# A change to a kernel

A Trainium2 kernel in raw Bass. Each change is traced through the code before it is run; then its result is given, and at the end why.

## The inputs

From the reference program:

~~~python
D_MODEL = 2048
BATCH = 1
SEQ = 256
DEPTH = 1
ATT_HEAD_DIM = 128
ATT_HEADS_PER_GROUP = 8
DILATION_GROUPS = ((128, 1), (512, 4), (2048, 16))
N_ATT_GROUPS = len(DILATION_GROUPS)
ATT_GROUP_WIDTH = ATT_HEADS_PER_GROUP * ATT_HEAD_DIM
ROPE_DIM = ATT_HEAD_DIM // 4
ROPE_THETA = 500000.0
ATT_BLOCK = 128
RET_HEADS = 8
RET_QK_DIM = D_MODEL // 16
RET_V_DIM = 2 * RET_QK_DIM
RET_CHUNK = 128
RET_ROT_BASE = 10000.0
N_EXPERT_GROUPS = 4
EXPERTS_PER_GROUP = 8
N_EXPERTS = N_EXPERT_GROUPS * EXPERTS_PER_GROUP
TOP_K = 2
EXPERT_HIDDEN = D_MODEL // 4
MOE_BLOCK = 128
ALPHA = (2.0 * DEPTH) ** 0.25
BETA = (8.0 * DEPTH) ** -0.25
LN_EPS = 1e-5
NEG_INF = -1e30
IN_SPLITS = (N_ATT_GROUPS * ATT_GROUP_WIDTH,) * 3 + (RET_HEADS * RET_QK_DIM,) * 2 + (RET_HEADS * RET_V_DIM,) * 2 + (D_MODEL,) * 2
IN_WIDTH = sum(IN_SPLITS)
kernel_name = "hybrid_dilated_attn_retention_hmoe_deepnorm"
_drawn_inputs = setup_inputs
def setup_inputs(seed: int = 0) -> dict:
    key = jax.random.key(seed)
    ks = jax.random.split(key, 17)
    f32 = jnp.float32
    L, D = DEPTH, D_MODEL
    nrm = lambda k, shape, scale: jax.random.normal(k, shape, f32) * scale
    return {
        "x": nrm(ks[0], (BATCH, SEQ, D), 1.0),
        "positions": jnp.broadcast_to(jnp.arange(SEQ, dtype=jnp.int32), (BATCH, SEQ)),
        "w_in": nrm(ks[1], (L, D, IN_WIDTH), D ** -0.5),
        "w_branch_attn": nrm(ks[2], (L, ATT_GROUP_WIDTH, D), ATT_GROUP_WIDTH ** -0.5),
        "w_branch_ret": nrm(ks[3], (L, RET_HEADS * RET_V_DIM, D), (RET_HEADS * RET_V_DIM) ** -0.5),
        "w_out": nrm(ks[4], (L, D, D), BETA * D ** -0.5),
        "ln1_scale": 1.0 + nrm(ks[5], (L, D), 0.02),
        "ln1_bias": nrm(ks[6], (L, D), 0.02),
        "w_group_router": nrm(ks[7], (L, D, N_EXPERT_GROUPS), D ** -0.5),
        "b_group_router": nrm(ks[8], (L, N_EXPERT_GROUPS), 0.01),
        "w_expert_router": nrm(ks[9], (L, N_EXPERT_GROUPS, D, EXPERTS_PER_GROUP), D ** -0.5),
        "b_expert_router": nrm(ks[10], (L, N_EXPERT_GROUPS, EXPERTS_PER_GROUP), 0.01),
        "w_expert_gate": nrm(ks[11], (L, N_EXPERTS, D, EXPERT_HIDDEN), D ** -0.5),
        "w_expert_up": nrm(ks[12], (L, N_EXPERTS, D, EXPERT_HIDDEN), D ** -0.5),
        "w_expert_down": nrm(ks[13], (L, N_EXPERTS, EXPERT_HIDDEN, D), BETA * EXPERT_HIDDEN ** -0.5),
        "ln2_scale": 1.0 + nrm(ks[14], (L, D), 0.02),
        "ln2_bias": nrm(ks[15], (L, D), 0.02),
    }
def setup_inputs(seed=0):
    import zlib
    import numpy as np
    out = dict(_drawn_inputs(seed))
    spreads = {}
    factors = {'b_group_router': 18.636, 'b_expert_router': 8.0, 'ln2_scale': 7.768, 'ln2_bias': 7.664}
    for name, (base, spread) in spreads.items():
        noise = np.random.default_rng([zlib.crc32(name.encode()), seed]).standard_normal(out[name].shape)
        drawn = base * np.exp(spread * noise) if base else spread * noise
        out[name] = __import__('jax').numpy.asarray(drawn.astype(out[name].dtype))
    for name, factor in factors.items():
        out[name] = (out[name] * factor).astype(out[name].dtype)
    return out
~~~

## The kernel

This version passes the check below. Parts that the changes do not touch are left out, as marked.

~~~python
import math
from contextlib import ExitStack
import numpy as np
import concourse.bass as bass
from concourse import mybir
F32 = mybir.dt.float32
F32R = mybir.dt.float32r
I32 = mybir.dt.int32
ALU = mybir.AluOpType
ACT = mybir.ActivationFunctionType
AX_X = mybir.AxisListType.X
P = 128
SEQ = 256
TOK = SEQ // P
D = 2048
KD = D // P
CH = 512
DH = 128
# ... lines 19 to 28 left out
HID = 512
KH = HID // P
ROWS = 32
QD = P // ROWS
QC = D // QD
ASSIGN = SEQ * 2
MORE = ASSIGN // ROWS
ALPHA = 2.0 ** 0.25
# ... lines 37 to 67 left out
READ = {c: TPC * c + TPC - 1 + LAG for c in range(NC)}
# ... lines 69 to 93 left out
KQ = 8
UNITS = 6
GU = 4
KB2 = KH // (UNITS - GU)
QS = KD // KQ
X_BANKS = 6
X_AFTER = ((0,), (1,), (2, 3), (4, 5), (6, 7))
ANGLES_AT, TRIG_AT, TABLES_AT = (4, 5, 6), 7, 8
PAIRS = 4
def place(kind, e):
    return 3 * e + (-1, 0, 4)[kind]
ORDER = sorted((place(kind, e), kind, e) for e in range(2 * PAIRS) for kind in range(3))
def loads_until(kind, k, parts):
    at = place(kind, k)
    return sum(1 for p, kd, _ in ORDER if p <= at and p % PAIRS == at % PAIRS and kd in parts)
LAST_PAIR = place(2, NE - 3) % PAIRS
MORE_PAIRS = (1, 2, 3)
ALL_LOADS = [[sum(1 for e in range(NE) for kind in range(3)
                  if (LAST_PAIR if (kind, e) == (2, NE - 1) else place(kind, e) % PAIRS) == q
                  and (c == 0 or kind < 2 or e >= NE - 2)) for c in range(2)] for q in range(PAIRS)]
EARLY = {14: (2, 0, 0), 30: (0, 0, 0)}
ROUTER_AT = (3, 4, 5, 6, 7, 8, 9)
WR_LOADS = 1 + NGRP + 2 * 2 + 2
Z_TURN = {11: 0, 18: 1, 26: 2}
# ... lines 118 to 124 stand in the diff
C_ID = 0
C_INV = C_ID + P
NI = ROT_A + ROT_R
C_FIRST = C_INV + NI
C_TRI = C_FIRST
C_QS = C_TRI + P
C_KS = C_QS + 2 * TOK * HH
C_MASK = C_KS + 2 * TOK * HH
C_END = C_MASK + KEYS
R_IOTA = 0
R_U = R_IOTA + ASSIGN
R_ONE = R_U + P
R_E = R_ONE + P
R_P = R_E + NE
R_ROW = R_P + 1
R_ID = R_ROW + 1
R_END = R_ID + P
def constants():
    t = np.arange(P)
    first = np.zeros((P, C_END), np.float32)
    col = C_MASK
    for tile in range(TOK):
        q = tile * P + t[:, None]
        k = np.arange((tile + 1) * P)[None, :]
        for window, dilation in GROUPS:
            ok = (k <= q) & (q - k <= window) & ((q - k) % dilation == 0)
            first[:, col:col + k.size] = np.where(ok, 0.0, NEG)
            col += k.size
    first[:, C_ID:C_ID + P] = np.eye(P)
    first[:, C_TRI:C_TRI + P] = t[:, None] <= t[None, :]
    inv_a = 500000.0 ** (-np.arange(0, 2 * ROT_A, 2) / (2 * ROT_A))
    inv_r = 10000.0 ** (-np.linspace(0.0, 1.0, ROT_R))
    first[:, C_INV:C_INV + NI] = np.concatenate([inv_a, inv_r])
    gamma = 1.0 - 2.0 ** (-5.0 - np.arange(HEADS))
    n = (np.arange(TOK)[None, :] * P + t[:, None]).astype(np.float64)
    for half in range(2):
        for tile in range(TOK):
            for h in range(HH):
                at = (half * TOK + tile) * HH + h
                g = gamma[half * HH + h]
                first[:, C_QS + at] = g ** n[:, tile]
                first[:, C_KS + at] = g ** -n[:, tile] * DH ** -0.5
    route = np.zeros((P, R_END), np.float32)
# ... lines 168 to 174 left out
    return first, route
def build(nc, x, positions, w_in, w_branch_attn, w_branch_ret, w_out, ln1_scale, ln1_bias,
# ... lines 177 to 185 left out
    XH = at("XH", 0, [KD, SEQ], F32R)
    XL = at("XL", 16, [KD, SEQ], F32R)
# ... lines 188 to 191 left out
    QT = at("QT", 96, [NG, HH, SEQ])
    KTT = at("KTT", 108, [NG, HH, SEQ])
    VA = at("VA", 120, [NG, TOK, CH])
    QRT = at("QRT", 132, [HH, SEQ])
    KRT = at("KRT", 136, [HH, SEQ])
    VR = at("VR", 140, [2, TOK, CH])
    GR = at("GR", 148, [2, TOK, CH])
    OT = at("OT", 156, [HEADS, SEQ])
    RT = at("RT", 164, [2 * HEADS, SEQ])
    NAT = at("NAT", 180, [TOK, CH])
    TH = at("TH", 184, [TOK, CH])
    SM = at("SM", 188, [KEYS])
# ... lines 204 to 207 left out
    ON = at("ON", 203.2, [TOK, DH])
# ... lines 209 to 215 left out
    RS = at("RS", 206.85, [TOK])
    EPS = at("EPS", 207.75, [TOK])
    BST = at("BST", 206.9, [TOK, 6])
    MV = at("MV", 206.95, [TOK, 2])
# ... lines 220 to 222 left out
    XN = at("XN", 96, [TOK, D])
# ... lines 224 to 229 left out
    RH = at("RH", 0, [2 * HEADS, SEQ], F32R)
    RL = at("RL", 16, [2 * HEADS, SEQ], F32R)
    OH = at("OH", 132, [HEADS, SEQ], F32R)
    OL = at("OL", 140, [HEADS, SEQ], F32R)
    MT = at("MT", 164, [KD, SEQ])
    MH = at("MH", 0, [KD, SEQ], F32R)
    ML = at("ML", 16, [KD, SEQ], F32R)
    Z = at("Z", 180, [TOK, D])
# ... lines 238 to 241 left out
    ZN = Z
    ZACC = at("ZACC", 0, [TOK, D])
    WT0 = [at(f"WT0_{c}", kb, [8 * CH]) for c, kb in enumerate((0, 24))]
    RC = at("RC", 196, [R_END])
# ... lines 246 to 253 left out
    SEL = at("SEL", 200.5, [TOK, ROWS])
# ... lines 255 to 258 left out
    OVER = at("OVER", 43, [NE, SEQ // ROWS - 1])
# ... lines 260 to 288 left out
    LATER = at("LATER", 41, [2, TOK, NE])
    AC = small("AC", [TOK, NE])
    CUM = small("CUM", [TOK, NE])
# ... lines 292 to 305 left out
    XE = at("XE", 16, [2, KD, ROWS])
# ... lines 307 to 309 left out
    HT = at("HT", 30, [KH, ROWS])
# ... lines 311 to 319 left out
    DIAG = at("DIAG", 40, [2, 2 * TOK, P])
    HIT = at("HIT", 40, [2, SEQ])
    HITW = at("HITW", 42, [2, SEQ])
    GS = at("GS", 31, [SEQ], F32R)
    YPR = at("YPR", 176, [2 * SEQ])
    WTR = at("WTR", 178, [2 * SEQ])
    BS2 = at("BS2", 199.75, [4, 6])
    MV2 = at("MV2", 200, [TOK, 2])
    VE2 = at("VE2", 200.1, [TOK])
    RSTD2 = at("RSTD2", 200.2, [TOK])
    PBASE = at("PBASE", 200.3, [1])
    WROW = at("WROW", 200.4, [1])
    WROWL = at("WROWL", 200.44, [1])
    GSL = at("GSL", 44, [SEQ], F32R)
    HTL = at("HTL", 45, [KH, ROWS])
    YHL = at("YHL", 16, [QC], F32R)
    YLL = at("YLL", 18, [QC], F32R)
    JUNK = at("JUNK", 128, [D])
    ZC = [at("ZC0", 136, [D]), at("ZC1", 16, [D])]
    SUMS = at("SUMS", 201.6, [TOK, 4])
    PS = ctx.enter_context(nc.psum_tensor("PS", [P, 8, CH], F32))
    S0, S1, S2, TB = 4, 5, 6, 7
    PL = 2 * P
    PST, PNS = 0, NE
    def sem(name):
        return ctx.enter_context(nc.semaphore(name))
    raw_landed = [sem(f"raw_landed{i}") for i in range(RING)]
# ... lines 347 to 353 stand in the diff
    nat_ready, rotated, g_used = sem("nat_ready"), sem("rotated"), sem("g_used")
    turned, turn_read = sem("turned"), sem("turn_read")
    scored, masked, exped = sem("scored"), sem("masked"), sem("exped")
    p_turned, pt_act, pt_dve, o_done, o_norm = (sem("p_turned"), sem("pt_act"), sem("pt_dve"),
                                                sem("o_done"), sem("o_norm"))
    r_scored, r_masked, r_done, r_stats, r_rstd, r_norm, r_turned, r_read = (
        sem("r_scored"), sem("r_masked"), sem("r_done"), sem("r_stats"), sem("r_rstd"),
        sem("r_norm"), sem("r_turned"), sem("r_read"))
    b_high, b_low, m_ready, m_turned, m_read = (sem("b_high"), sem("b_low"), sem("m_ready"),
                                                sem("m_turned"), sem("m_read"))
    y_read, xc_landed, z_done = sem("y_read"), sem("xc_landed"), sem("z_done")
    m_high, m_low = sem("m_high"), sem("m_low")
    rc_landed, wr_landed, ln_stats, ln_rstd, nmr_ready = (
        sem("rc_landed"), sem("wr_landed"), sem("ln_stats"), sem("ln_rstd"), sem("nmr_ready"))
    router_ready, cc_sums, cc_read, z3_done, zt_turned, zt_read, lg_sums = (
        sem("router_ready"), sem("cc_sums"), sem("cc_read"), sem("z3_done"), sem("zt_turned"), sem("zt_read"),
        sem("lg_sums"))
    z_norm = sem("z_norm")
    placed, diag_ready, row_sums, row_read = sem("placed"), sem("diag_ready"), sem("row_sums"), sem("row_read")
    g_max, g_exp, v_diff, v_exp, assigned, counted, val_ready, row_done, table_ready = (
        sem("g_max"), sem("g_exp"), sem("v_diff"), sem("v_exp"), sem("assigned"), sem("counted"),
        sem("val_ready"), sem("row_done"), sem("table_ready"))
    sel_ready, gathered, xg_stored, xe_turned, xe_stored = (sem("sel_ready"), sem("gathered"), sem("xg_stored"),
                                                            sem("xe_turned"), sem("xe_stored"))
    members, ranked, xe_first = sem("members"), sem("ranked"), sem("xe_first")
    w_landed = [[sem(f"w_landed{q}_{c}") for c in range(2)] for q in range(PAIRS)]
    gu_used, d_used, w_ready = sem("gu_used"), sem("d_used"), sem("w_ready")
    odd_copied, h_summed = sem("odd_copied"), sem("h_summed")
    tanh_done, h_ready, h_turned, ht_ready = sem("tanh_done"), sem("h_ready"), sem("h_turned"), sem("ht_ready")
    y_act, y_dve, g_ready, spread, added = (sem("y_act"), sem("y_dve"), sem("g_ready"),
                                            sem("spread"), sem("added"))
    t_landed = [sem(f"t_landed{c}") for c in range(2)]
    s1_landed, s2_landed, s1_spread, based, c_rstd, rows_done, stored = (
        sem("s1_landed"), sem("s2_landed"), sem("s1_spread"), sem("based"), sem("c_rstd"),
        sem("rows_done"), sem("stored"))
    a_steps, a_mean, a_stats, z_more, last_landed = (
        sem("a_steps"), sem("a_mean"), sem("a_stats"), sem("z_more"), sem("last_landed"))
    x_rows = x.rearrange("b (t p) d -> p (b t) d", p=P)
# ... lines 392 to 410 left out
        dve.wait_ge(hi_done, tile + 1)
        dve.tensor_tensor(WL[:, i % RING], RAW[:, i % RING], WH[:, i % RING].bitcast(F32),
                          ALU.subtract).then_inc(lo_done, 1)
    def multiply_tile(pe, tile, i, high, low, k0, bank, first, last):
        pe.wait_ge(lo_done, tile + RING + 1)
        for j in range(KT):
            for t in range(TOK):
                hs, ls = (s[:, k0 + j, t * P:(t + 1) * P] for s in (high, low))
                wh, wl = WH[:, i % RING, j], WL[:, i % RING, j]
                end = last and j == KT - 1
                pe.matmul(PS[:, bank + t], hs, wh, start=first and j == 0, stop=False)
                pe.matmul(PS[:, bank + t], hs, wl, start=False, stop=False)
                mm = pe.matmul(PS[:, bank + t], ls, wh, start=False, stop=end)
        mm.then_inc(tile_used, 1)
        return mm
    GU_BANK, HT_BANK, Y_BANK, XE_BANK, SPREAD = 0, 1, 2, 3, 4
    def gu_bank(item):
        return 6 if isinstance(item, int) and item == 0 else GU_BANK
    def xe_bank(item):
# ... lines 430 to 435 stand in the diff
        return SPREAD + 2 * n if t == 0 else 2 - 2 * n
    block = ctx.enter_context(nc.Block())
# ... lines 438 to 444 stand in the diff
        for half in range(2):
            for c, (_, _, col, step) in enumerate(CHUNKS):
                for i in range(TPC):
                    load_tile(sp, half * TILES + c * TPC + i, i,
                              w_in_k[:, KT * i:KT * i + KT, half * step + col:half * step + col + CH])
                    if half == 0 and c == 0:
                        if i < 4:
                            load_x(i)
                        if i == 3:
                            sp.dma_start(POSI[:], positions.rearrange("b (t p) -> p (b t)", p=P),
                                         allow_slow_non_contiguous=True).then_inc(pos_landed, 16)
                        if i == 5:
                            sp.dma_start(CST[:, C_FIRST:C_END], consts[:, C_FIRST:C_END]).then_inc(m_landed, 16)
        def load_block(kind, k, expert, c):
            q = place(kind, k) % PAIRS
            if kind == 2:
                src = down_w[:, expert, c, :]
            else:
                src = (gate_w, up_w)[c][:, bass.ds(expert, 1), kind, :].rearrange("p e n -> p (e n)")
# ... lines 464 to 477 left out
        def load_router(m):
# ... lines 479 to 483 left out
            elif m <= NGRP:
# ... lines 485 to 511 left out
        for n in range(OUT):
            j, i = divmod(n, TPC)
            load_tile(sp, T3 + n, n, w_o_k[:, KT * i:KT * i + KT, j * CH:(j + 1) * CH])
            if n == 12:
                sp.wait_ge(m_low, KD)
                sp.dma_start(XC[:], x_rows[:, :, 0:CH]).then_inc(xc_landed, 16)
            if i == TPC - 2 and j:
                sp.wait_ge(z_done, j)
                sp.dma_start(XC[:], x_rows[:, :, j * CH:(j + 1) * CH]).then_inc(xc_landed, 16)
# ... lines 521 to 564 left out
        sp.wait_ge(table_ready, 1)
        n_more = sp.value_load(ITAB[0:1, MORE:MORE + 1], min_val=0, max_val=MORE)
        with sp.If(n_more > 0):
            with sp.Fori(0, MORE) as i:
                with sp.If(i < n_more):
                    sp.wait_ge(d_used, i * 2 + (NE + 1) * 2)
                    expert = sp.value_load(ITAB[0:1, bass.ds(i, 1)], min_val=0, max_val=NE - 1)
                    for kind in range(2):
                        for c in range(2):
                            sp.dma_start(W[MORE_PAIRS[kind]][:, c], (gate_w, up_w)[c][:, bass.ds(expert, 1), kind, :]
                                         .rearrange("p e n -> p (e n)")).then_inc(w_landed[MORE_PAIRS[kind]][c], 16)
                    sp.dma_start(W[MORE_PAIRS[2]][:].rearrange("p u n -> p (u n)"), whole_down[:, bass.ds(expert, 1), :]
                                 .rearrange("p e d -> p (e d)")).then_inc(w_landed[MORE_PAIRS[2]][0], 16)
        for n, (t, c0, width) in enumerate(PIECES):
            sp.wait_ge(rows_done, n + 1)
            sp.dma_start(out_rows[:, t, c0:c0 + width], ZACC[:, t, c0:c0 + width]).then_inc(stored, 16)
        sp.wait_ge(stored, 16 * len(PIECES))
    @block.tensor
    def _(pe):
# ... lines 584 to 597 stand in the diff
            for k in (2 * b, 2 * b + 1):
                for t in range(TOK):
                    c0 = (k % 2) * SEQ + t * P
                    mm = pe.transpose(PS[:, 2 + b % X_BANKS, c0:c0 + P], XN[:, t, k * P:(k + 1) * P], ident)
# ... lines 602 to 607 stand in the diff
            else:
                pe.wait_ge(sums_read, half * NP + PLAIN.index(c) + 2)
        def att_scores(half, h):
            pe.wait_ge(turn_read, half * NT + turn_index("chunk", 2 * NG - 1, 1) + 2)
            if h:
                pe.wait_ge(o_norm, half * HH + h)
            for t in range(TOK):
                n = (t + 1) * P
                for g in range(NG):
                    dst = PS[:, S0, g * P:g * P + n] if t == 0 else (
                        PS[:, S1:S2 + 1].rearrange("p b n -> p (b n)")[:, g * n:(g + 1) * n])
                    mm = pe.matmul(dst, QT[:, g, h, t * P:(t + 1) * P], KTT[:, g, h, 0:n],
                                   start=True, stop=True)
            mm.then_inc(scored, 1)
        def att_turn(half, h):
            pe.wait_ge(exped, half * HH + h + 1)
            for n in range(9):
                bank, col = (S0, n) if n < 3 else (S1 + (n - 3) // 4, (n - 3) % 4)
                mm = pe.transpose(PS[:, bank, col * P:(col + 1) * P], SM[:, n * P:(n + 1) * P], ident)
# ... lines 627 to 639 left out
        def ret_scores(half, h):
# ... lines 641 to 645 left out
            pe.matmul(PS[:, S0, 0:SEQ], KRT[:, h, 0:P], QRT[:, h, :], start=True, stop=True)
            pe.matmul(PS[:, S0, SEQ:SEQ + P], KRT[:, h, P:SEQ], QRT[:, h, P:SEQ], start=True,
                      stop=True).then_inc(r_scored, 1)
        def ret_values(half, h):
# ... lines 650 to 653 left out
            for t in range(TOK):
                for k in range(t + 1):
                    c0 = t * P if k == 0 else SEQ
# ... lines 657 to 660 left out
        def ret_turn(half, h):
# ... lines 662 to 664 left out
            for f in range(2):
                for t in range(TOK):
                    mm = pe.transpose(PS[:, S2, f * SEQ + t * P:f * SEQ + (t + 1) * P],
# ... lines 668 to 715 left out
        for n in range(BR):
            j, a, i = branch_tile(n)
            if i == 0:
# ... lines 719 to 721 left out
                elif j:
                    pe.wait_ge(y_read, 2 * (j - 1) + (1 if a else 2))
                elif a:
# ... lines 725 to 783 left out
        upper, ones = RC[:, R_U:R_U + P], RC[:, R_ONE:R_ONE + P]
# ... lines 785 to 790 left out
        keep_busy(2, FILL, rid, RC[:, R_IOTA:R_IOTA + CH])
        pe.wait_ge(members, 1)
        pe.matmul(PS[:, 6, 0:2 * TOK], upper, AC[:, :, 0:2], start=True, stop=False)
        pe.matmul(PS[:, 6, 2:2 * TOK], ones, AC[:, 0, 0:2], start=False, stop=True).then_inc(ranked, 1)
        def place_rows():
            pe.wait_ge(assigned, 1)
            pe.matmul(PS[:, 1, PL:PL + 2 * NE], upper, AC[:].rearrange("p t e -> p (t e)"), start=True, stop=False)
            pe.matmul(PS[:, 1, PL + NE:PL + 2 * NE], ones, AC[:, 0], start=False, stop=False)
            pe.matmul(PS[:, 1, PL:PL + 2 * NE], ones, CUM[:].rearrange("p t e -> p (t e)"), start=False,
                      stop=True).then_inc(placed, 1)
        def count_rows():
            pe.matmul(PS[:, 7, PST:PST + NE], ones, CUM[:, 0], start=True, stop=True)
            pe.matmul(PS[:, 7, PNS:PNS + NE], ones, AC[:, 0], start=True, stop=False)
            pe.matmul(PS[:, 7, PNS:PNS + NE], ones, AC[:, 1], start=False, stop=True).then_inc(counted, 1)
        def gather(item):
            pe.wait_ge(sel_ready, item * TOK + TOK)
            if isinstance(item, int) and item < 2:
                pe.wait_ge(z_norm, TOK)
            else:
                pe.wait_ge(xe_stored, item * QS)
            sel, bank = (SEL1 if isinstance(item, int) and item == 1 else SEL), xe_bank(item)
            for t in range(TOK):
                channels = ZN[:, t].rearrange("p (j c h k) -> p j h c k", j=QS, h=QD // QS, k=KQ * QS // QD)
                for m in range(QD):
                    mm = pe.matmul(PS[m * ROWS:(m + 1) * ROWS, bank].rearrange("p (c k) -> p c k", c=P),
                                   sel[:, t], channels[:, m // 2, m % 2], start=t == 0, stop=t == TOK - 1)
            mm.then_inc(gathered, 1)
        def turn_rows(item):
            pe.wait_ge(xg_stored, item + 1)
            for k in range(KD // QD):
                mm = pe.transpose(PS[:, xe_bank(item), k * P:(k + 1) * P],
                                  xg(item)[:].rearrange("p (c k) -> p k c", c=P)[:, k], rid)
            mm.then_inc(xe_turned, 1)
        def gate_up(item, k4, q, rows, more=False):
            by_place = isinstance(item, int) and item == 0 and q == 0
            if not by_place:
                pe.wait_ge(xe_stored, item * QS + (q + 1))
            pair_q = MORE_PAIRS[q] if more else place(q, k4) % PAIRS
            apart = isinstance(item, int) and item == 0 and q == 1
            for m in range(2):
                if apart:
                    pe.wait_ge(t_landed[m], 16)
                elif more:
                    pe.wait_ge(w_landed[pair_q][m], item * 16 + 16 * (ALL_LOADS[pair_q][m] + 1 - NE))
                elif m == 0:
                    pe.wait_ge(w_landed[pair_q][0], item * 12 + (16 * loads_until(q, k4, (0, 1, 2)) - 12 * k4))
                else:
                    pe.wait_ge(w_landed[pair_q][1], item * 8 + (16 * loads_until(q, k4, (0, 1)) - 8 * k4))
            for j in range(KQ):
                k = KQ * q + j
                odd = j % 2
                if by_place and j < KQ - 1:
                    pe.wait_ge(xe_first, j + 1)
                elif by_place:
                    pe.wait_ge(xe_stored, 1)
                for m in range(2):
                    c0 = (2 * odd + m) * ROWS
                    w = WT0[m] if apart else W[pair_q][:, m]
                    mm = pe.matmul(PS[c0:c0 + ROWS, gu_bank(item)], rows[:, k, 0:ROWS],
                                   w[:, j * HID:(j + 1) * HID], start=k < 2, stop=k >= KD - 2)
            mm.then_inc(gu_used, 2)
        def turn_hidden(item):
            if isinstance(item, int):
                pe.wait_ge(h_ready, item + 1)
            for b in range(KH):
                mm = pe.transpose(PS[:, HT_BANK, b * ROWS:(b + 1) * ROWS],
                                  HB[0:ROWS].rearrange("p (c b) -> p b c", b=KH)[:, b],
                                  RC[0:ROWS, R_ID:R_ID + ROWS])
            mm.then_inc(h_turned, 1)
        def turn_hidden_more(item):
            pe.wait_ge(h_ready, item + 1)
            for b in range(KH):
                mm = pe.matmul(PS[:, HT_BANK, b * ROWS:(b + 1) * ROWS],
                               HB[0:ROWS].rearrange("p (c b) -> p b c", b=KH)[:, b],
                               RC[0:ROWS, R_ID:R_ID + ROWS], start=True, stop=True)
            mm.then_inc(h_turned, 1)
        def down(item, k4, blocks, first=False, halves=False, more=False):
            pair_q = MORE_PAIRS[2] if more else place(2, k4) % PAIRS
            for b in blocks:
                if b == 0:
                    pe.wait_ge(ht_ready, item + 1)
                    if not first:
                        pe.wait_ge(y_dve, item)
                if halves:
                    if b % KB2 == 0:
                        pe.wait_ge(w_landed[pair_q][b // KB2], 16 * ALL_LOADS[pair_q][b // KB2])
                elif b == 0 and more:
                    pe.wait_ge(w_landed[pair_q][0], item * 16 + 16 * (ALL_LOADS[pair_q][0] + 1 - NE))
                elif b == 0:
                    pe.wait_ge(w_landed[pair_q][0], item * 12 + (16 * loads_until(2, k4, (0, 1, 2)) - 12 * k4))
                if first and b == KB2:
                    pe.wait_ge(w_landed[pair_q][1], 16)
                for m in range(QD):
                    col = (b % KB2) * D + m * QC
                    mm = pe.matmul(PS[m * ROWS:(m + 1) * ROWS, y_bank(False)], HT[:, b],
                                   W[pair_q][:, b // KB2, col:col + QC], start=b == 0, stop=b == KH - 1)
                if b % KB2 == KB2 - 1:
                    mm.then_inc(d_used, 1)
        def down_last():
            item = NE - 1
            pe.wait_ge(ht_ready, item + 1)
            for b in range(KH):
# ... lines 893 to 895 left out
                elif b == KB2:
                    pe.wait_ge(w_landed[LAST_PAIR][1], 16 * ALL_LOADS[LAST_PAIR][1])
                elif b == KH - 1:
                    pe.wait_ge(last_landed, 16)
                for m in range(QD):
                    col = (b % KB2) * D + m * QC
                    mm = pe.matmul(PS[m * ROWS:(m + 1) * ROWS, y_bank(True)], HTL[:, b],
                                   W[LAST_PAIR][:, u, col:col + QC], start=b == 0, stop=b == KH - 1)
                if b % KB2 == KB2 - 1:
                    mm.then_inc(d_used, 1)
        def spread_rows(item, t):
# ... lines 907 to 909 left out
            pe.wait_ge(added, item * 4 + 2 * t + 2)
            for part, y in ((0, YH), (1, YL)):
                if t == 0 and part == 1:
                    pe.wait_ge(y_dve, item + 1)
                for m in range(QD):
                    rows = slice(m * ROWS, (m + 1) * ROWS)
                    mm = pe.matmul(PS[:, SPREAD + m], GS[rows, t * P:(t + 1) * P], y[rows, :],
                                   start=part == 0, stop=part == 1)
                    if part == 1 and m % 2:
                        mm.then_inc(spread, 1)
        def spread_last(item, t, n):
            last = item == NE - 1
            gs, parts = (GSL, (YHL, YLL)) if last else (GS, (YH, YL))
            for part in range(2):
                for m in range(2):
                    rows = slice((2 * n + m) * ROWS, (2 * n + m + 1) * ROWS)
                    mm = pe.matmul(PS[:, last_bank(t, n) + m], gs[rows, t * P:(t + 1) * P],
                                   parts[part][rows, :], start=part == 0 and not last, stop=part == 1 and last)
            mm.then_inc(spread, 1)
# ... lines 929 to 973 stand in the diff
            gate_up(i + 2, k2, 0, take(k % 2))
            turn_hidden(i + 1)
            spread_rows(i, 0)
            gather(i + 3)
            gate_up(i + 2, k2, 1, take(k % 2))
            turn_rows(i + 3)
            down(i + 1, k1, range(KH))
            spread_rows(i, 1)
        with pe.Fori(0, NE // PAIRS - 1) as four:
            for k in range(PAIRS):
                ahead(four * PAIRS + k, k)
        ahead(NE - 4, 0)
        pe.wait_ge(h_summed, NE - 1)
        gate_up(NE - 1, 3, 0, take(1))
        turn_hidden(NE - 2)
        spread_rows(NE - 3, 0)
        gate_up(NE - 1, 3, 1, take(1))
        down(NE - 2, 2, (0, 1), halves=True)
        spread_rows(NE - 3, 1)
        turn_hidden(NE - 1)
        down(NE - 2, 2, (2, 3), halves=True)
# ... lines 995 to 1009 left out
        with pe.If(n_more > 0):
            with pe.Fori(0, MORE) as i:
                with pe.If(i < n_more):
                    pe.wait_ge(y_dve, i + NE)
                    gather(i + NE)
                    turn_rows(i + NE)
                    for q in range(QS):
                        gate_up(i + NE, 0, q, take(0), more=True)
                    turn_hidden_more(i + NE)
                    down(i + NE, 0, range(KH), more=True)
# ... lines 1020 to 1022 left out
    def _(act):
# ... lines 1024 to 1030 left out
        def read_chunk(half, c):
# ... lines 1032 to 1034 left out
            if c in NATS:
# ... lines 1036 to 1038 left out
                elif before:
# ... lines 1040 to 1042 left out
                if kind in ("qr", "kr"):
                    c0 = (C_QS if kind == "qr" else C_KS) + half * TOK * HH
                    for t in range(TOK):
                        for h in range(HH):
                            at_s = c0 + t * HH + h
                            last = act.activation(NAT[:, t, h * DH:(h + 1) * DH], PS[:, pair(half, c) + t, h * DH:(h + 1) * DH],
                                                  ACT.Copy, scale=CST[:, at_s:at_s + 1])
                    last.then_inc(nat_ready, 1)
                else:
                    act.activation(NAT[:], src, ACT.Copy).then_inc(nat_ready, 1)
            elif kind == "va":
                act.activation(VA[:, g], src, ACT.Copy).then_inc(sums_read, 1)
            elif kind == "vr":
# ... lines 1056 to 1060 left out
        def read_turn(half, n, kind, a, t):
            act.wait_ge(turned, half * NT + n + 1)
            if kind == "head":
                dst = OT[:, half * HH + a:half * HH + a + 1].rearrange("p o n -> p (o n)")
                src = PS[:, TB, 0:SEQ]
# ... lines 1066 to 1071 left out
        def att_exp(half, h):
            act.wait_ge(masked, half * HH + h + 1)
            act.activation(SM[:, 0:NG * P], SM[:, 0:NG * P], ACT.Exp, bias=NM[:, 0:1],
                           accum_out=SUM[:, 0:1])
            act.activation(SM[:, NG * P:KEYS], SM[:, NG * P:KEYS], ACT.Exp, bias=NM[:, 1:2],
                           accum_out=SUM[:, 1:2]).then_inc(exped, 1)
        def att_pt(half, h):
            act.wait_ge(p_turned, half * HH + h + 1)
            act.activation(PT[:, NG * P:KEYS], PS[:, S1:S2 + 1].rearrange("p b n -> p (b n)")[:, 0:NG * SEQ],
# ... lines 1081 to 1158 left out
        for t in range(TOK):
            act.activation(ZN[:, t], Z[:, t], ACT.Identity, bias=NMR[:, t:t + 1],
# ... lines 1161 to 1175 left out
        def rows_scaled(item, buf):
            first = isinstance(item, int) and item == 0
            act.wait_ge(xe_turned, item + 1)
            for j in range(QS):
                for k in range(KQ):
                    if first and j == 0 and k:
                        last.then_inc(xe_first, 1)
                    at_k = KQ * j + k
                    c0 = at_k % 4 * P + at_k // 4 * ROWS
                    last = act.activation(XE[:, buf, at_k], PS[:, xe_bank(item), c0:c0 + ROWS], ACT.Identity,
                                          bias=LSB[:, 1, at_k:at_k + 1], scale=LSB[:, 0, at_k:at_k + 1])
                last.then_inc(xe_stored, 1)
        def hidden_copy(item, ht=HT):
            act.wait_ge(h_turned, item + 1)
            act.activation(ht[:].rearrange("p b n -> p (b n)"), PS[:, HT_BANK, 0:KH * ROWS],
                           ACT.Copy).then_inc(ht_ready, 1)
        def y_high(item, last=False):
            act.wait_ge(d_used, (item + 2) * (UNITS - GU))
            act.wait_ge(w_ready, item + 1)
            if not last and (not isinstance(item, int) or item):
                act.wait_ge(spread, item * 4)
            act.activation((YHL if last else YH)[:], PS[:, y_bank(last)], ACT.Copy,
                           scale=(WROWL if last else WROW)[:, 0:1]).then_inc(y_act, 1)
# ... lines 1199 to 1221 left out
        y_high(NE - 1, last=True)
        def row_stats(run, t):
            step = (run * TOK + t) * 4
            sums = SUMS[:, t]
            for n in range(2):
                if not run:
                    act.wait_ge(added, NE * 4 - 4 + 4 * t + 2 * n)
                z, junk = (s[:, n * 2 * QC:(n + 1) * 2 * QC] for s in (ZACC[:, t], JUNK[:]))
# ... lines 1230 to 1236 left out
            act.wait_ge(a_mean, run * TOK + t + 1)
            act.activation(JUNK[:], ZACC[:, t], ACT.Square, bias=MV2[:, t, 0:1],
                           accum_out=sums[:, 3:4]).then_inc(a_steps, 1)
            act.wait_ge(a_steps, step + 4)
            act.activation(MV2[:, t, 1:2], sums[:, 3:4], ACT.Copy, scale=1.0 / D).then_inc(a_stats, 1)
        for t in range(TOK):
            row_stats(0, t)
        n_more = act.value_load(ITAB[0:1, MORE:MORE + 1], min_val=0, max_val=MORE)
        with act.If(n_more > 0):
            with act.Fori(0, MORE) as i:
                with act.If(i < n_more):
                    rows_copy(i + NE)
                    rows_scaled(i + NE, 0)
                    odd_copy(i + NE)
                    hidden_tanh(i + NE)
                    hidden_copy(i + NE)
                    y_high(i + NE)
            act.wait_ge(z_more, 1)
            for t in range(TOK):
# ... lines 1256 to 1262 stand in the diff
                dve.wait_ge(pos_landed, 16)
                dve.tensor_copy(POSF[:], POSI[:])
                dve.memset(HALFN[:], -0.5)
                dve.drain()
                for t in range(TOK):
                    dve.tensor_scalar(ANG[:, t], CST[:, C_INV:C_INV + NI], POSF[:, t:t + 1], None, ALU.mult)
                dve.drain()
                for f, quarter in ((0, 0.25), (1, 0.0)):
                    dve.tensor_scalar(TURN[:, f], ANG[:], 1.0 / (2 * math.pi), quarter, ALU.mult, ALU.add)
            c1 = 6.28125
            c2 = float(np.float32(math.floor((2 * math.pi - c1) * 2 ** 21) / 2 ** 21))
            c3 = 2 * math.pi - c1 - c2
            if part == 1:
                whole = 1.5 * 2.0 ** 23
                dve.tensor_scalar(TURN[:], TURN[:], whole, whole, ALU.add, ALU.subtract)
                dve.drain()
                for f in range(2):
                    dve.scalar_tensor_tensor(RED[:, f], TURN[:, f], -c1, ANG[:], ALU.mult, ALU.add)
                dve.drain()
                dve.scalar_tensor_tensor(RED[:], TURN[:], -c2, RED[:], ALU.mult, ALU.add)
            if part == 2:
# ... lines 1284 to 1325 left out
        def att_mask(half, h):
# ... lines 1327 to 1330 left out
            for t, (a, b, src) in enumerate((
                    (0, n, PS[:, S0, 0:n]),
                    (n, KEYS, PS[:, S1:S2 + 1].rearrange("p b n -> p (b n)")[:, 0:KEYS - n]))):
                dve.tensor_tensor_reduce(SM[:, a:b], src, CST[:, C_MASK + a:C_MASK + b], DH ** -0.5, -3e38,
# ... lines 1335 to 1341 left out
        def att_norm(half, h):
            dve.wait_ge(o_done, half * HH + h + 1)
            for t in range(TOK):
                last = dve.tensor_scalar(ON[:, t], PS[:, S0, t * P:(t + 1) * P], RS[:, t:t + 1], None, ALU.mult)
            last.then_inc(o_norm, 1)
        def ret_mask(half, h):
# ... lines 1348 to 1350 left out
            dve.tensor_copy(ST[:, P:SEQ], PS[:, S0, P:SEQ])
            dve.tensor_tensor(ST[:, SEQ:SEQ + P], PS[:, S0, SEQ:SEQ + P], tri, ALU.mult).then_inc(r_masked, 1)
        def ret_norm(half, h):
# ... lines 1354 to 1357 left out
            for t in range(TOK):
                last = dve.bn_aggr(MV[:, t], BST[:, t])
            last.then_inc(r_stats, 1)
# ... lines 1361 to 1428 left out
        def router_weights(m):
# ... lines 1430 to 1434 left out
            elif m <= 4:
                ks = slice(4 * (m - 1), 4 * m)
# ... lines 1437 to 1451 left out
        def residual(j):
# ... lines 1453 to 1456 left out
            dve.scalar_tensor_tensor(Z[:, :, j * CH:(j + 1) * CH], XC[:], ALPHA,
# ... lines 1458 to 1481 left out
        for t in range(TOK):
            dve.scalar_tensor_tensor(Z[:, t, 3 * CH:D], XC[:, t], ALPHA, PS[:, out_pair(3) + t], ALU.mult,
# ... lines 1484 to 1542 left out
        for t in range(TOK):
            last = dve.tensor_tensor(CUM[:, t], LATER[:, 0, 0], LATER[:, 0, 1], ALU.add)
        last.then_inc(assigned, 1)
        dve.wait_ge(ranked, 1)
        for t in range(TOK):
            dve.scalar_tensor_tensor(SEL[:, t], RC[:, R_IOTA:R_IOTA + ROWS], PS[:, 6, 2 * t:2 * t + 1],
                                     AC[:, t, 0:1].broadcast_to((P, ROWS)), ALU.is_equal,
                                     ALU.mult).then_inc(sel_ready, 1)
        for t in range(TOK):
            dve.scalar_tensor_tensor(SEL1[:, t], RC[:, R_IOTA:R_IOTA + ROWS], PS[:, 6, 2 * t + 1:2 * t + 2],
                                     AC[:, t, 1:2].broadcast_to((P, ROWS)), ALU.is_equal,
                                     ALU.mult).then_inc(sel_ready, 1)
# ... lines 1555 to 1562 left out
        def select(at):
# ... lines 1564 to 1566 left out
            for t in range(TOK):
                dve.scalar_tensor_tensor(SEL[:, t], RC[:, R_IOTA:R_IOTA + ROWS], at[:, 1, t:t + 1],
                                         SELF[:, t], ALU.is_equal, ALU.add).then_inc(sel_ready, 1)
        def select_next(item):
            dve.drain()
            dve.wait_ge(gathered, item)
            dve.tensor_scalar(YD[:], YD[:], -float(ROWS), None, ALU.add)
            dve.drain()
            select(YD)
# ... lines 1576 to 1596 left out
        steps = SEQ // ROWS - 1
        dve.tensor_tensor(OVER[:], NS[:, :, None].broadcast_to((P, NE, steps)),
                          RC[:, R_IOTA + ROWS:R_IOTA + SEQ:ROWS][:, None, :].broadcast_to((P, NE, steps)), ALU.is_gt)
# ... lines 1600 to 1617 left out
        select_next(2)
# ... lines 1619 to 1630 left out
        for f, v in enumerate((YPOS, WT)):
            for n in range(2):
                for t in range(TOK):
                    last = dve.tensor_scalar(DIAG[:, f, TOK * n + t], ident, v[:, n, t:t + 1], None, ALU.mult)
        last.then_inc(diag_ready, 1)
# ... lines 1636 to 1646 left out
        def hidden(item):
            dve.wait_ge(odd_copied, item + 1)
            dve.tensor_tensor(GSUM_H[0:ROWS], PS[0:ROWS, gu_bank(item)], GB[0:ROWS], ALU.add)
            dve.tensor_tensor(USUM_H[0:ROWS], PS[ROWS:2 * ROWS, gu_bank(item)], UB[0:ROWS],
                              ALU.add).then_inc(h_summed, 1)
            dve.wait_ge(tanh_done, item + 1)
            dve.scalar_tensor_tensor(SG[0:ROWS], TG[0:ROWS], 1.0, GSUM_H[0:ROWS], ALU.add, ALU.mult)
            dve.drain()
            dve.scalar_tensor_tensor(HB[0:ROWS], SG[0:ROWS], 0.5, USUM_H[0:ROWS], ALU.mult,
                                     ALU.mult).then_inc(h_ready, 1)
# ... lines 1657 to 1669 left out
        def y_low(item, last=False):
            dve.wait_ge(y_act, item + 1)
            dve.scalar_tensor_tensor((YLL if last else YL)[:], PS[:, y_bank(last)],
                                     (WROWL if last else WROW)[:, 0:1], (YHL if last else YH)[:].bitcast(F32),
                                     ALU.mult, ALU.subtract).then_inc(y_dve, 1)
        def add_half(item, t, n, at):
            dve.wait_ge(spread, item * 4 + (2 * t + n + 1))
            z = ZACC[:, t, n * 2 * QC:(n + 1) * 2 * QC].rearrange("p (m c) -> p m c", m=2)
            dve.tensor_tensor(z, PS[:, at:at + 2], z, ALU.add).then_inc(added, 1)
        def add_rows(item, t):
            for n in range(2):
                add_half(item, t, n, SPREAD + 2 * n)
        def add_last(t):
            for n in range(2):
                dve.wait_ge(spread, NE * 4 - 4 + (2 * t + n) + (1 if t and n else 0))
                z = ZACC[:, t, n * 2 * QC:(n + 1) * 2 * QC].rearrange("p (m c) -> p m c", m=2)
                at = last_bank(t, n)
                dve.tensor_tensor(z, PS[:, at:at + 2], z, ALU.add).then_inc(added, 2)
        def norm_base(j):
# ... lines 1689 to 1715 stand in the diff
            y_low(i)
            add_rows(i, 0)
            select_next(i + 4)
            hidden(i + 2)
            row_weights(i + 1)
            add_rows(i, 1)
            row_tokens(i + 1)
        y_low(NE - 4)
        add_rows(NE - 4, 0)
        hidden(NE - 2)
        row_weights(NE - 3)
        add_rows(NE - 4, 1)
        row_tokens(NE - 3)
        y_low(NE - 3)
        add_rows(NE - 3, 0)
        row_weights(NE - 2)
        hidden(NE - 1)
        add_rows(NE - 3, 1)
        row_tokens(NE - 2)
# ... lines 1735 to 1737 left out
        y_low(NE - 1, last=True)
# ... lines 1739 to 1741 left out
        with dve.If(n_more > 0):
            with dve.Fori(0, MORE) as i:
                with dve.If(i < n_more):
                    select_next(i + NE)
                    hidden(i + NE)
# ... lines 1747 to 1756 left out
        for t in range(TOK):
            dve.wait_ge(a_mean, t + 1)
            for h in range(2):
                cols = slice(h * 2 * CH, (h + 1) * 2 * CH)
                dve.scalar_tensor_tensor(ZC[t][:, cols], ZACC[:, t, cols], MV2[:, t, 0:1], S2B[:, cols],
# ... lines 1762 to 1764 left out
            for tile, c0, width in PIECES:
                if tile == t:
                    cols = slice(c0, c0 + width)
                    dve.scalar_tensor_tensor(ZACC[:, t, cols], ZC[t][:, cols], RSTD2[:, t:t + 1], B2B[:, cols],
                                             ALU.mult, ALU.add).then_inc(rows_done, 1)
    @block.gpsimd
    def _(pool):
        pool.memset(EPS[:], LN_EPS)
        pool.drain()
        def rstd(var, tmp, dst, half_neg, wait, value, done):
# ... lines 1775 to 1777 left out
            pool.tensor_tensor(dst, tmp, half_neg, ALU.pow).then_inc(done, 1)
# ... lines 1779 to 1783 left out
        pool.wait_ge(table_ready, 1)
# ... lines 1785 to 1793 left out
def kernel(**inputs):
# ... lines 1795 to 1800 left out
    first, route = constants()
    both = [(n, _np.ascontiguousarray(inputs[n])) for n in _INS] + [("first", first), ("route", route)]
# ... lines 1803 to 1805 left out
    args.append(nc.dram_tensor("out_dram", (1, SEQ, D), _mybir.dt.float32, kind="ExternalOutput").ap())
# ... lines 1807 to 1809 left out
~~~

## The check

Each version is built for the chip and then run in the instruction-level simulator with its race detector on. The run must end, and the outputs must be finite and agree with the reference within bounds. A version can fail by a data race, a semaphore race, a deadlock, NaN or inf, wrong values, a read of memory that it has not written, or a refusal by the build. The simulator fills memory that was never written with NaN and refuses most reads of bytes that still belong to an earlier tile.

## Change 1, to the kernel above

~~~diff
--- before.py
+++ after.py
@@ -118,7 +118,7 @@
 Z_COPY = {n + 2: j for n, j in Z_TURN.items()}
 Z_LOGIT = {n + 4: j for n, j in Z_TURN.items()}
 CC_AT = 16
-FILL = 7
+FILL = 5
 LATE = {12: (0, 0, 1), 15: (2, 0, 1), 18: (0, 1, 0), 21: (0, 1, 1)}
 PIECES = [(0, 0, 2 * CH), (0, 2 * CH, 2 * CH)] + [(1, j * CH, CH) for j in range(4)]
 KEYS = NG * P + NG * SEQ
@@ -347,7 +347,7 @@
     hi_done, lo_done, tile_used = sem("hi_done"), sem("lo_done"), sem("tile_used")
     sums_read = sem("sums_read")
     x_landed = [sem(f"x_landed{q}") for q in range(4)]
-    warm_ready = sem("warm_ready")
+    x_first, warm_ready = sem("x_first"), sem("warm_ready")
     pos_landed, c_landed, m_landed = sem("pos_landed"), sem("c_landed"), sem("m_landed")
     x_turned, x_high, x_low, red_done, trig_done = (sem("x_turned"), sem("x_high"), sem("x_low"),
                                                     sem("red_done"), sem("trig_done"))
@@ -430,6 +430,8 @@
         return SPREAD + 1 if isinstance(item, int) and item == 1 else XE_BANK
     def xg(item):
         return XG1 if isinstance(item, int) and item == 1 else XG
+    def norm_bank(j):
+        return SPREAD + 2 * (j % 2)
     def y_bank(last):
         return GU_BANK if last else Y_BANK
     def last_bank(t, n):
@@ -438,7 +440,13 @@
     @block.sync
     def _(sp):
         def load_x(q):
-            sp.dma_start(XN[:, :, q * CH:(q + 1) * CH], x_rows[:, :, q * CH:(q + 1) * CH]).then_inc(x_landed[q], 16)
+            if q == 0:
+                for part, done in ((0, x_first), (1, x_landed[0])):
+                    cols = slice(part * SEQ, (part + 1) * SEQ)
+                    sp.dma_start(XN[:, :, cols], x_rows[:, :, cols]).then_inc(done, 16)
+            else:
+                sp.dma_start(XN[:, :, q * CH:(q + 1) * CH],
+                             x_rows[:, :, q * CH:(q + 1) * CH]).then_inc(x_landed[q], 16)
         sp.sem_inc(lo_done, RING)
         sp.sem_inc(w_landed[place(2, 0) % PAIRS][0], 16)
         sp.dma_start(CST[:, 0:C_FIRST], consts[:, 0:C_FIRST]).then_inc(c_landed, 16)
@@ -584,14 +592,16 @@
         ident = CST[:, C_ID:C_ID + P]
         pe.sem_inc(gu_used, GU)
         pe.sem_inc(d_used, UNITS - GU)
-        def keep_busy(bank, count, ones, zeros):
+        def keep_busy(bank, count, left, right):
             for _ in range(count):
-                pe.matmul(PS[:, bank], ones, zeros, start=True, stop=True)
+                pe.matmul(PS[:, bank], left, right, start=True, stop=True)
         pe.wait_ge(warm_ready, 1)
         keep_busy(0, 3, SM[:, 0:P], SM[:, P:P + CH])
         pe.wait_ge(c_landed, 16)
         def turn_x(b):
-            if b % 2 == 0:
+            if b == 0:
+                pe.wait_ge(x_first, 16)
+            elif b == 1 or b % 2 == 0:
                 pe.wait_ge(x_landed[b // 2], 16)
             if b >= X_BANKS:
                 pe.wait_ge(x_low, b - X_BANKS + 1)
@@ -602,6 +612,7 @@
             mm.then_inc(x_turned, 1)
         turn_x(0)
         turn_x(1)
+        keep_busy(0, 1, SM[:, 0:P], SM[:, P:P + CH])
         def chunk_read(half, c):
             if c in NATS:
                 pe.wait_ge(nat_ready, half * len(NATS) + NATS.index(c) + 1)
@@ -929,45 +940,46 @@
         def take(item):
             return XE[:, item % 2]
         def spread_norm(j):
-            if j == 0:
+            if j == 1:
+                pe.wait_ge(table_ready, 1)
+            if j < 2:
                 pe.wait_ge(s1_landed, 32)
-                pe.wait_ge(xe_stored, 2 * QS)
             else:
-                pe.wait_ge(based, j)
+                pe.wait_ge(based, j - 1)
             for v in range(2):
                 for r in range(QD):
                     row = v * KD + j * QD + r
-                    mm = pe.matmul(PS[:, SPREAD + v, r * P:(r + 1) * P],
+                    mm = pe.matmul(PS[:, norm_bank(j) + v, r * P:(r + 1) * P],
                                    RC[0:2 * KD, R_ID + row:R_ID + row + 1].broadcast_to((2 * KD, P)), LN1R[0:2 * KD],
                                    start=True, stop=True)
             mm.then_inc(s1_spread, 1)
         gather(0)
         place_rows()
         turn_rows(0)
+        count_rows()
+        pe.wait_ge(sel_ready, 2 * TOK)
+        gate_up(0, 0, 0, take(0))
         gather(1)
-        count_rows()
-        gate_up(0, 0, 0, take(0))
+        gate_up(0, 0, 1, take(0))
         turn_rows(1)
-        gate_up(0, 0, 1, take(0))
         gate_up(1, 1, 0, take(1))
         gather(2)
+        gate_up(1, 1, 1, take(1))
         turn_hidden(0)
         pe.wait_ge(diag_ready, 1)
         for f in range(2):
             pe.matmul(PS[:, 6 + f], ones, DIAG[:, f].rearrange("p a n -> p (a n)"), start=True,
                       stop=True).then_inc(row_sums, 1)
+        turn_rows(2)
+        down(0, 0, range(KH), first=True)
         spread_norm(0)
-        turn_rows(2)
-        spread_norm(1)
-        gate_up(1, 1, 1, take(1))
         pe.wait_ge(val_ready, 1)
         pe.wait_ge(row_read, 2)
         pe.matmul(PS[0:1, 6, 0:MORE], VAL[:, 0:1], rid[:, 0:MORE], start=True, stop=True)
         pe.matmul(PS[0:1, 6, MORE:MORE + 1], VAL[:, 1:2], rid[:, 0:1], start=True,
                   stop=True).then_inc(row_done, 1)
-        down(0, 0, range(KH), first=True)
-        spread_norm(2)
-        spread_norm(3)
+        for j in range(1, 4):
+            spread_norm(j)
         def ahead(i, k):
             k1, k2 = (k + 1) % PAIRS, (k + 2) % PAIRS
             pe.wait_ge(h_ready, i + 2)
@@ -1256,7 +1268,7 @@
                 row_stats(1, t)
     @block.vector
     def _(dve):
-        dve.memset(SM[:, 0:P + CH], 0.0).then_inc(warm_ready, 1)
+        dve.memset(SM[:, 0:P + CH], 1.0).then_inc(warm_ready, 1)
         def angles(part):
             if part == 0:
                 dve.wait_ge(c_landed, 16)
@@ -1689,27 +1701,25 @@
             dve.wait_ge(s1_spread, j + 1)
             cols = slice(j * CH, (j + 1) * CH)
             for t in range(TOK):
-                dve.scalar_tensor_tensor(ZACC[:, t, cols], ZN[:, t, cols], ALPHA, PS[:, SPREAD], ALU.mult, ALU.mult)
+                dve.scalar_tensor_tensor(ZACC[:, t, cols], ZN[:, t, cols], ALPHA, PS[:, norm_bank(j)], ALU.mult, ALU.mult)
             dve.drain()
             for t in range(TOK):
-                last = dve.scalar_tensor_tensor(ZACC[:, t, cols], PS[:, SPREAD + 1], ALPHA, ZACC[:, t, cols], ALU.mult,
-                                                ALU.add)
+                last = dve.scalar_tensor_tensor(ZACC[:, t, cols], PS[:, norm_bank(j) + 1], ALPHA, ZACC[:, t, cols],
+                                                ALU.mult, ALU.add)
             last.then_inc(based, 1)
         hidden(0)
+        select_next(3)
+        hidden(1)
         for f, rows in enumerate((YPR, WTR)):
             dve.wait_ge(row_sums, f + 1)
             dve.tensor_copy(rows[:], PS[:, 6 + f]).then_inc(row_read, 1)
-        norm_base(0)
-        norm_base(1)
-        select_next(3)
         dve.wait_ge(row_done, 1)
         dve.tensor_copy(ITAB[0:1, 0:MORE + 1], PS[0:1, 6, 0:MORE + 1]).then_inc(table_ready, 1)
         dve.tensor_scalar(PBASE[:], RC[:, R_ROW:R_ROW + 1], float(-ROWS), None, ALU.add)
-        hidden(1)
         row_weights(0)
         row_tokens(0)
-        norm_base(2)
-        norm_base(3)
+        for j in range(4):
+            norm_base(j)
         dve.drain()
         dve.sem_inc(added, 2)
         with dve.Fori(0, NE - 4) as i:
~~~

### Trace

1. The diff, in order.
   - `FILL` 7 to 5: the number of bank 2 filler matmuls.
   - New semaphore `x_first`; `load_x(0)` split into XN columns 0:256 and 256:512.
   - New `norm_bank(j)` = 4 or 6.
   - `keep_busy` parameters renamed; `turn_x` waits changed; one filler into bank 0 after `turn_x(1)`.
   - `spread_norm`: bank pair by parity, waits `table_ready`, `s1_landed`, `based` at j-1; the wait `xe_stored, 2 * QS` goes.
   - PE prologue reordered: `count_rows`, `gate_up`, `gather(1)`, `turn_rows`, `down(0)`, norms.
   - SM memset from 0.0 to 1.0.
   - `norm_base` reads `norm_bank(j)`; DVE prologue reordered.

2. Split load. `turn_x(0)` reads k = 0, 1, XN columns 0:256; the first DMA fills them and increments `x_first` by 16, and it waits for 16. `turn_x(1)` reads columns 256:512 and waits `x_landed[0]` 16, the second DMA. b = 2 waits `x_landed[1]`. Each semaphore has one DMA, so a full count means landed data, as the Trainium skill's DMA page requires. No gap here.

3. Filler. `keep_busy(0, 1, ...)` reads SM columns 0:640, written by the memset before `warm_ready`. It writes bank 0; `turn_x` uses banks 2 to 7. Later bank 0 sums come from the same engine with `start=True`, and PE matmuls complete in program order. Are ones harmful in SM? The softmax writes SM before using it, after `scored`. The output 128.0 is finite and is discarded. Fewer `FILL` matmuls carry no increment, so no count moves.

4. Bank 6 at `gate_up(0, 0, 0)`. DVE reads `PS[:, 6, ...]` for SEL and SEL1, four increments of `sel_ready`. Before, `gather(1)` waited 4 ahead of this gate_up. Now `pe.wait_ge(sel_ready, 2 * TOK)` = 4 stands before it. The hazard is closed by that new line.

5. `count_rows` in bank 7 now runs before the `sel_ready` 4 wait. It follows `place_rows`, which waits `assigned` 1 and so has the CUM and AC data. The SEL reads that follow `assigned` on DVE use bank 6, not 7. The printed lines show no bank 7 reader between `assigned` and `counted`; some DVE lines there are left out.

6. Gathers. `gather(1)` writes bank 5; `turn_rows(1)` overwrites bank 5 after `xg_stored` 2. `gather(2)` waits `sel_ready` 6 and `xe_stored` 4, then writes bank 3. `select_next(2)` waits `gathered` 2, and `gather(1)` stands before `gather(2)` on PE, so no cycle arises between these. Could ACT want `gathered` 2 before it scales item 0? `gate_up(0,0,0)` now waits `xe_first` and `xe_stored` 1 ahead of `gather(1)`. If ACT ran `rows_copy(1)` before `rows_scaled(0)`, that would be a cycle. The deciding ACT prologue is left out. The later loop prints copy then scaled for one item, which is the order that is free of the cycle; the existence of XG1 leaves some doubt.

7. XE buffers. `rows_scaled(2)` writes buffer 0 after `xe_turned` 3, from `turn_rows(2)`, behind both `gate_up(0)` halves. `rows_scaled(3)` writes buffer 1 after `turn_rows(3)`, behind `gate_up(1,1,1)`. `gu_used` still grows in the sequence item 0 q 0, q 1, item 1 q 0, q 1, so load waits mean the same thing.

8. HB. DVE now runs `hidden(0)`, `select_next(3)`, `hidden(1)`; the old `norm_base(0)` wait on `s1_spread`, which came after `turn_hidden(0)`, no longer precedes `hidden(1)`. May `hidden(1)` write HB while `turn_hidden(0)` reads it? `gate_up(1,1,1)` now precedes `turn_hidden(0)`, so `gu_used` alone gives no cover. `hidden(1)` waits `odd_copied` 2 and `tanh_done` 2 from ACT. If ACT runs `hidden_copy(0)`, which waits `h_turned` 1, before `hidden_tanh(1)`, HB is safe. The printed loop for extra items runs tanh, then hidden_copy, per item, which fits that order. The prologue lines themselves are left out, so this rests on ACT's order.

9. `select_next(3)` rewrites YD and SEL after `gathered` 3, which is `gather(2)`, the last reader of SEL. `sel_ready` reaches 8 for `gather(3)`. Counts agree.

10. Banks 6 and 7 for row sums: `hidden(0)` read bank 6 before `h_ready` 1, which `turn_hidden(0)` waits for; bank 7 counts are used before `diag_ready`. Row sums come next. VAL matmuls into bank 6 wait `row_read` 2.

11. `spread_norm` by hand.
    - j = 0: banks 4 and 5. ACT's reading of bank 5 for item 1 ends at `xe_stored` 4; the removed wait is covered by `gather(2)` and `gate_up(1,1,1)`, both waiting 4 earlier.
    - j = 1: banks 6 and 7. `table_ready` 1 follows the ITAB copy from bank 6 and, in DVE order, both row copies; bank 7 is also covered by `row_read` 2.
    - j = 2: banks 4 and 5, `based` 1, after `norm_base(0)` drained its first reads and signalled on its last.
    - j = 3: banks 6 and 7, `based` 2.
    `norm_base(0)` through (3) read the matching pair after `s1_spread` 1 to 4. While DVE reads 4 and 5, PE writes 6 and 7, and never the same bank.

12. Cycle check. PE runs `down(0)` (`ht_ready` 1 from ACT) and `spread_norm(0)`, then issues `row_done`; DVE needs `row_sums` 2 then `row_done`, and `hidden(1)` before them needs only gate_up(1), already issued. `spread_norm(1)` waits `table_ready`, which comes after `row_done`. `row_weights(0)` and `row_tokens(0)` before `norm_base(0)` depend on nothing later than `down(0)` in the printed lines. The chain moves on.

13. ZACC. It lies at 0 to 16 KiB, under WT0_0, read by `gate_up(0,0,1)`. `norm_base(0)` writes after `s1_spread` 1, behind that gate_up. `spread_rows(0, 0)` over banks 4 to 7 waits `added` 2, given by `dve.sem_inc(added, 2)` after a drain behind `norm_base(3)`. Closed.

14. Forecast. No fault is proved. The riskiest access is the HB write in `hidden(1)`, closed by `tanh_done` 2 if `hidden_copy(0)` precedes it on ACT; next is the `gather(1)` move. The bank changes all have their waits. The version is expected to pass, with a race on HB or a hang as the remaining risks.

Verdict before the run: it passes the check (chance of passing: 75 in 100).

### Result

The version passed the check. It also gave the right result on a Trainium2 chip.

## Why change 1 passed

A near version failed with a data race:

~~~text
PsumBankConflict: PSUM bank conflict (core 0): PE WRITE(PS) and the earlier DVE READ(PS) both use PSUM bank 6, partitions 0-31, and nothing orders them: the earlier instruction is DVE instruction #761 and engine PE is only synchronized with DVE instructions through #759.
[cut]
~~~

From that version to this one:

~~~diff
--- before.py
+++ after.py
@@ -958,4 +958,5 @@
         turn_rows(0)
         count_rows()
+        pe.wait_ge(sel_ready, 2 * TOK)
         gate_up(0, 0, 0, take(0))
         gather(1)
~~~

The place where this reorder could most easily break is PSUM bank 6. `gu_bank(0)` returns 6, so `gate_up(0, 0, 0, take(0))` writes that bank. DVE still reads it there to build SEL and SEL1 from `PS[:, 6, 2 * t:2 * t + 1]` and `PS[:, 6, 2 * t + 1:2 * t + 2]`, four instructions that each increment `sel_ready`.

Before the change, `gather(1)` stood ahead of the gate_up and waited for `sel_ready` 4. The change moves it behind. `gather(0)` waits only for 2, the two SEL instructions. The new line `pe.wait_ge(sel_ready, 2 * TOK)` restores 4 before the first write.

The near version lacks exactly this line. Its message reports a PE write and a DVE read in bank 6, partitions 0-31, with PE synchronized through #759 and the read at #761. That fits the first gate_up matmul, whose `c0` is 0, against the second SEL1 read, two instructions after the second SEL read. The message does not print the pair's code, so this is the likely pair.

The deciding rule, that two engines on one bank and quadrant must be ordered, comes from the message and agrees with the Trainium skill's PSUM page.

The trace in hindsight. The forecast was right. Step 4 decided it: four increments, old cover by `gather(1)`, new wait for 4. The near run confirms it.

Step 12 is false in "`hidden(1)` before them needs only gate_up(1)": `hidden` also waits `odd_copied` 2 and `tanh_done` 2, which come from ACT.

Step 8 (HB) and step 6 (order of the item 0 and item 1 copies) rested on ACT's left-out prologue; step 5 and step 10 rested on left-out DVE lines for bank 7, and step 12 on left-out lines of the row helpers. The pass shows no race or hang at those places in the checker, and the chip run gave the right result. Step 14 ranks HB as riskiest; the run of the near version shows bank 6 to be a break that one line prevents.

To carry over. When a PE step that carried a wait is moved behind another that writes the same PSUM bank a DVE instruction still reads, count the semaphore value still waited for ahead of the first write and compare it with the number of DVE reads that increment it.
